# A change to a kernel

A Trainium2 kernel in raw Bass. Each change is traced through the code before it is run; then its result is given, and at the end why.

## The inputs

From the reference program:

~~~python
D_MODEL = 1024
BATCH = 1
SEQ = 256
DEPTH = 2
N_MIXERS = 2
N_HEADS = 16
HEAD_DIM = D_MODEL // N_HEADS
Q_BLOCK = 128
CONV_WIDTH = 3
D_FF = 4 * D_MODEL
PLE_DIM = 256
N_ATTN = (DEPTH + 1) // 2
N_CONV = DEPTH // 2
RMS_EPS = 1e-6
NEG_INF = -1e30
CHUNK = 64
N_A_LAYERS = DEPTH // 2
N_B_LAYERS = DEPTH - N_A_LAYERS
RWKV_HEAD = 64
RWKV_HEADS = D_MODEL // RWKV_HEAD
DECAY_LORA = 64
A_LORA = 64
GATE_LORA = 160
LNX_EPS = 64e-5
DA_HEAD_DIM = 64
DA_HEADS = D_MODEL // (2 * DA_HEAD_DIM)
DA_V_DIM = 2 * DA_HEAD_DIM
ROPE_DIM = DA_HEAD_DIM // 4
ROPE_THETA = 500000.0
SUBLN_EPS = 1e-5
D_FF_2 = ((8 * D_MODEL + 3 * 256 - 1) // (3 * 256)) * 256
NORM_EPS = 1e-6
_drawn_inputs = setup_inputs
def setup_inputs(seed=0):
    out = dict(first_inputs(seed))
    for name, value in second_inputs(seed + 1).items():
        if name != "x":
            out[name + "_2"] = value
    return out
def setup_inputs(seed=0):
    import zlib
    import numpy as np
    out = dict(_drawn_inputs(seed))
    spreads = {}
    factors = {'g_mix_2': 6.025,
     'g_ffn_2': 40.462,
     'rw_w1_2': 24.266,
     'rw_w2_2': 23.449,
     'rw_a0_2': 6.699,
     'rw_k_k_2': 123.078,
     'rw_k_a_2': 4.032,
     'rw_lnx_w_2': 200.0,
     'rw_lnx_b_2': 200.0,
     'kv_g_2': 200.0,
     'k_norm_g_2': 200.0,
     'da_q_norm_g_2': 200.0,
     'da_lam_q1_2': 4.24,
     'da_lam_k1_2': 3.249,
     'da_lam_q2_2': 46.01,
     'da_lam_k2_2': 8.0,
     'da_subln_g_2': 200.0,
     'rw_w0_2': 3.651}
    for name, (base, spread) in spreads.items():
        noise = np.random.default_rng([zlib.crc32(name.encode()), seed]).standard_normal(out[name].shape)
        drawn = base * np.exp(spread * noise) if base else spread * noise
        out[name] = __import__('jax').numpy.asarray(drawn.astype(out[name].dtype))
    for name, factor in factors.items():
        out[name] = (out[name] * factor).astype(out[name].dtype)
    return out
~~~

## The kernel

This version passes the check below. Parts that the changes do not touch are left out, as marked.

~~~python
import concourse.bass as bass
from concourse import mybir
import math
import numpy as np
F32 = mybir.dt.float32
F32R = mybir.dt.float32r
ALU = mybir.AluOpType
ACT = mybir.ActivationFunctionType
AX = mybir.AxisListType
D = 1024
S = 256
NH = 16
NEG = -1.0e30
EM05 = 0.6065306597126334
LAM_INIT = 0.8 - 0.6 * math.exp(-0.3)
C_ID = 0
C_M1 = 128
C_I64 = 192
C_LV = 256
C_SUC = 576
C_SUI = 896
C_BD = 1152
C_CM = 1280
C_DM = 1408
C_TRI = 1536
C_ONE = 1664
C_COS = 1792
C_SIN = 1808
C_N = 1824
def constant_array():
    c = np.zeros((128, C_N), np.float32)
    i = np.arange(128)
    r, q = i[:, None], i[None, :]
    same = (r // 64) == (q // 64)
    c[:, C_ID:C_ID + 128] = np.eye(128)
    r6, q6 = r % 64, np.arange(64)[None, :]
    c[:, C_M1:C_M1 + 64] = (r6 % 2 == 1) & (q6 == r6 - 1)
    c[:, C_I64:C_I64 + 64] = r6 == q6
    c[:, C_SUC:C_SUC + 64] = r6 < q6
    c[:, C_SUC + 64:C_SUC + 128] = r6 <= q6
    for n in range(5):
        m = 2 << n
        c[:, C_LV + 64 * n:C_LV + 64 * (n + 1)] = ((r6 // m) % 2 == 1) & ((q6 // m) == (r6 // m) - 1)
    c[:, C_SUI:C_SUI + 128] = same & (r < q)
    c[:, C_SUI + 128:C_SUI + 256] = same & (r <= q)
    c[:, C_BD:C_BD + 128] = same
    c[:, C_CM:C_CM + 128] = np.where(q > r, np.float32(NEG), 0)
    c[:, C_DM:C_DM + 128] = np.where((q // 64) > (r // 64), np.float32(NEG), 0)
    c[:, C_TRI:C_TRI + 128] = r <= q
    c[:, C_ONE:C_ONE + 128] = 1.0
    inv = np.power(np.float32(500000.0), -np.arange(0, 16, 2, dtype=np.float32) / np.float32(16))
    ang = np.arange(256, dtype=np.float32)[:, None] * inv[None, :].astype(np.float32)
    c[:, C_COS:C_COS + 16] = np.cos(ang).reshape(2, 128, 8).transpose(1, 0, 2).reshape(128, 16)
    c[:, C_SIN:C_SIN + 16] = np.sin(ang).reshape(2, 128, 8).transpose(1, 0, 2).reshape(128, 16)
# ... lines 55 to 62 stand in the diff
    "output_pool": "bv0 bv yp ycp ygp mean0 var0 var1 var2 bg gw ygw",
    "own_dve": "none q4 q c2 ns0 hhd kk tb0 ysum ymean yvar yn yw nq0 rope nl pth z0 rkk",
    "gates_act": "expf lnf explam ft",
    "gates_dve": "gates lam ff gain2",
    "weights_pool": "wa0 first mc md rg",
    "conv_act": "cn cg zc zh",
    "conv_dve": "zp c3 zb cl",
    "inputs_act": "kn ts lf sig pp rn gf gg vna mh ht shsq",
    "inputs_dve": "bo ka kk0 mix mixd mixl mixw mk nat ns one rkm tk vnd xg",
}
SHARED = {name: group for group, names in GROUPS.items() for name in names.split()}
class Signals:
    def __init__(self, nc, table):
        self.nc, self.table, self.sems, self.count = nc, table, {}, {}
    def sem(self, name):
        name = SHARED.get(name, name)
        if self.nc is not None and name not in self.sems:
            self.sems[name] = self.nc.alloc_semaphore("s_" + name)
        return self.sems.get(name)
    def step(self, name, key, by):
        shared = SHARED.get(name, name)
        self.count[shared] = self.count.get(shared, 0) + by
        self.table[(name,) + key] = self.count[shared]
        return self.sem(name), by
    def inc(self, name, *key):
        return self.step(name, key, 1)
    def dma(self, name, *key):
        return self.step(name, key, 16)
    def at(self, name, *key):
        return self.sem(name), self.table[(name,) + key] if self.nc is not None else 1
class Waits:
    def __init__(self, e):
        self.e, self.past = e, {}
    def wait_ge(self, sem, value):
        if sem is not None and self.past.get(sem.name, 0) < value:
            self.past[sem.name] = value
            self.e.wait_ge(sem, value)
class Counting:
    def __getattr__(self, name):
        return self.call
    def call(self, *args, **kw):
        return self
NSPLIT, NSTAGE, NPAR = 6, 4, 2
FG = [512] * 4 + [256, 512]
EDGE = 4
def eighth(units, name):
    return units.first[name] + 7
class Units:
    def __init__(self, A):
        self.src, self.cols, self.gain, self.first = [], [], [], {}
# ... lines 113 to 226 left out
    def add(self, src, cols=D, gain=None, whole=False):
# ... lines 228 to 240 left out
class Memory:
    def __init__(self, nc):
# ... lines 243 to 246 left out
        self.PS = nc.alloc_psum_tensor("PS", [128, 4096], F32)
# ... lines 248 to 253 left out
        self.CC = self.sb("CC", [128, C_N])
# ... lines 255 to 264 left out
        self.ID = self.CC[:, 0:128]
        self.ONES = self.CC[:, C_ONE:C_ONE + 128]
# ... lines 267 to 296 left out
        self.RN, self.KK, self.KN = ar("RN", 5, [128, 2, D]), ar("KK", 6, [128, 2, D]), ar("KN", 12, [128, 2, D])
        self.TS, self.SG, self.AG = ar("TS", 7, [128, 2, D]), ar("SGR", 7, [128, 2, D]), ar("AGR", 8, [128, 2, D])
        self.PI, self.PP, self.PX = ar("PI", 11, [128, 2, D]), ar("PP", 13, [128, 2, D]), ar("PX", 0, [128, 2, D])
        self.TT, self.VN, self.GG = ar("TT", 7, [128, 2, D]), ar("VN", 2, [128, 2, D]), ar("GGR", 3, [128, 2, D])
        self.NS, self.BO, self.PE = sm(320, 32), sm(352, 32), sm(384, 32)
        self.lanes = [self.lane(s) for s in range(4)]
        self.RF = [ar(f"RF{i + 1}", 6, [128, 2, 512]) for i in range(2)]
        self.HF = [ar(f"HF{i + 1}", 8, [128, 2, 512]) for i in range(2)]
        self.QK, self.QS, self.QK2 = ar("QK", 6, [128, 2, D]), ar("QS", 7, [128, 2, D]), ar("QK2", 12, [128, 2, D])
        self.RP = ar("RT", 8, [128, 5, 2 * 16 * 8], F32, 3072)
        self.KT2, self.QT2, self.V2 = ar("KT2", 9, [128, 8, S]), ar("QT2", 10, [128, 8, S]), ar("V2", 11, [128, 2, D])
        self.OQ, self.ON = ar("OQ", 13, [128, S], F32, 2048), ar("ON", 13, [128, S], F32, 4096)
        self.scr = nc.dram_tensor("scr", (16, S), F32).ap()
        self.scr2 = nc.dram_tensor("scr2", (4, D), F32).ap()
    def at(self, name, where, shape, dt=F32):
        return self.nc.alloc_sbuf_tensor_at(name, shape, dt, offset=where)
    def place(self, nbytes):
        o = self.top
        self.top += (nbytes + 31) // 32 * 32
        assert self.top <= self.end, (self.top, self.end)
        return o
    def sb(self, name, shape, dt=F32):
        return self.at(name, self.place(4 * math.prod(shape[1:])), shape, dt)
    def ar(self, name, slot, shape, dt=F32, extra=0):
        return self.at(name, self.arena + slot * self.slot + extra, shape, dt)
    def small(self, lo, n=1):
        return self.SM[:, lo:lo + n]
    def bank(self, b, lo=0, hi=512, p0=0, p1=128):
        return self.PS[p0:p1, b * 512 + lo:b * 512 + hi]
    def pair(self, b):
        return self.PS[:, b * 512:b * 512 + 1024]
    def blocks4(self, b):
        return self.pair(b).rearrange("p (b t) -> p b t", b=4)
    def lane(self, s):
        z = Lane()
        sl = [(0, 1), (11, 13), (4, 7), (9, 10)][s]
        def cut(name, j, extra, shape):
            return self.ar(f"{name}_{s}", sl[j], shape, F32, extra)
        z.T4 = cut("T4", 0, 0, [128, 2, 4, 128])
        z.LG = cut("LG", 0, 4096, [128, 2, 2, 128])
        z.MG = cut("MG", 0, 6144, [128, 2, 2, 128])
        z.XX = cut("XX", 1, 0, [128, 2, 2, 64])
        z.XT = cut("XT", 1, 1024, [128, 2, 2, 64])
        z.Z = cut("Z", 1, 2048, [128, 2, 2, 64])
        z.TC = cut("TC", 1, 0, [128, 3, 64])
        z.AM = cut("AM", 1, 3072, [128, 2, 2, 128])
        z.ET = cut("ET", 1, 3072, [128, 2, 2, 64])
        z.WZ = cut("WZ", 1, 5120, [128, 2, 2, 128])
        z.QT = cut("QT", 1, 7168, [128, 2, 2, 64])
        b0 = (4, 6, 0, 2)[s]
        z.bk, z.s = (b0, b0 + 1), s
        z.two = self.pair(b0).rearrange("p (b x) -> p b x", b=2)
        return z
# ... lines 350 to 355 stand in the diff
    return slice(128 * m, 128 * m + 128)
def tensor_program(e, M, U, sg):
    inc, at = sg.inc, sg.at
    w = Waits(e)
    bank, CC, ID, ONES, SW = M.bank, M.CC, M.ID, M.ONES, M.SW
    XS0, XS1 = M.XS
    def mm(o, l, r, start, stop):
        return e.matmul(o, l, r, start=start, stop=stop, skip_group_check=True)
    def tr(o, x):
        return e.transpose(o, x, ID)
    def busy(n, b, c=C_LV, width=512):
        for _ in range(n):
            mm(bank(b, 0, width), ID, CC[:, c:c + width], True, True)
    def split(i):
        w.wait_ge(*at("lo", i))
        return M.SH[i % NSPLIT], M.SL[i % NSPLIT]
    def whole(i):
        w.wait_ge(*at("hi", i))
        return SW[i % NSPLIT]
    def product(o, x, y, start, stop):
        mm(o, x[0], y[0], start, False)
        mm(o, x[0], y[1], False, False)
        return mm(o, x[1], y[0], False, stop)
    def across(i, xs, k, m, banks, start, stop):
        h, l = split(i)
        for n in range(2):
            c = slice(n * 512, n * 512 + 512)
            t = product(bank(banks[2 * m + n]), [x[:, k, tokens(m)] for x in xs], (h[:, c], l[:, c]), start, stop)
        return t
    def columns(s, us, xs, ks, banks, first, last):
        for i, k in zip(us, ks):
            t = across(i, xs, k, 0, banks, first and k == ks[0], last and k == ks[-1])
            if k == ks[-1] and s:
                t.then_inc(*inc("acc", s))
            across(i, xs, k, 1, banks, first and k == ks[0], last and k == ks[-1]).then_inc(*inc("used", i))
    def columns_end(s, us, xs, ks, banks, first):
        for m in range(2):
            for i, k in zip(us, ks):
                t = across(i, xs, k, m, banks, first and k == ks[0], k == ks[-1])
                if m:
                    t.then_inc(*inc("used", i))
                elif k == ks[-1]:
                    t.then_inc(*inc("acc", s))
    def rows(us, xs, ks, banks, first, last, nblk=8):
        for i, k in zip(us, ks):
            h, l = split(i)
            for f in range(nblk):
                o, c = bank(banks[f // 2], (f % 2) * 256, (f % 2) * 256 + 256), tokens(f)
                t = product(o, (h[:, c], l[:, c]), [x[:, k, :] for x in xs],
# ... lines 405 to 472 left out
    for m in range(2):
        t = mm(bank(5, m * 16, m * 16 + 16), M.FT[:, tokens(m)], CC[0:16, 0:16], True, True)
# ... lines 475 to 478 left out
    mm(bank(6, 0, 128, 0, 16), M.FL[:, 0:16], CC[:, C_TRI:C_TRI + 128], True, True)
    mm(bank(6, 128, 256, 0, 16), M.FL[:, 0:16], ONES, True, False)
    mm(bank(6, 128, 256, 0, 16), M.FL[:, 16:32], CC[:, C_TRI:C_TRI + 128], False, True).then_inc(*inc("gate", 1))
# ... lines 482 to 484 left out
    def attention(a, QT, KT, V, uv, uo):
# ... lines 486 to 507 left out
        for s in range(12):
# ... lines 509 to 516 left out
            if s < 8:
# ... lines 518 to 521 left out
                for qb, (c0, c1) in enumerate(ATTN_BLOCKS):
                    for hl in range(2):
                        t = mm(bank(hl, c0, c1), QT[half(hl), s, tokens(qb)], KT[half(hl), s, 0:c1 - c0], True, True)
# ... lines 525 to 717 left out
    for b in range(4):
        t = mm(bank(4 + b), CC[:, C_SUI + 128:C_SUI + 256], M.SG[:, b // 2, (b % 2) * 512:(b % 2) * 512 + 512], True, True)
# ... lines 720 to 759 left out
    def ob(z, b, lo, n, h):
        return bank(z.bk[b], lo, lo + n, 64 * h, 64 * h + 64)
    NAT = (M.KK, M.RN, M.AG, M.KN)
    def natural(x, p, m, c, h):
        return x[half(c), m, p * 128 + 64 * h:p * 128 + 64 * h + 64]
    def lane_turn(p, z):
        for m in range(2):
            if p < 4:
                w.wait_ge(*(at("gg", 0), at("gg", 1), at("vna"), at("vnd"))[z.s])
            else:
                w.wait_ge(*at("yd" if m else "ya", p - 4))
# ... lines 771 to 773 left out
    def lane_gram(p, z):
        T4 = z.T4
        for m in range(2):
            w.wait_ge(*at("t4", p, m))
        for m, c, h in QUADS:
            mm(ob(z, h, m * 128, 128, c).rearrange("p (x t) -> p x t", x=2), T4[half(h), m, 2, half(c)], T4[half(h), m, 0:2, half(c)], True, True)
        for m, c, h in QUADS:
            t = mm(ob(z, h, 256 + m * 64, 64, c), T4[half(h), m, 0, half(c)], T4[half(h), m, 2, half(c)], True, True)
        t.then_inc(*inc("gram", p, 0))
    def lane_gram2(p, z):
        T4 = z.T4
        w.wait_ge(*at("lgc", p))
        for m, c, h in QUADS:
            t = mm(ob(z, h, m * 128, 128, c).rearrange("p (x t) -> p x t", x=2), T4[half(h), m, 3, half(c)], T4[half(h), m, 0:2, half(c)], True, True)
        t.then_inc(*inc("gram", p, 1))
    def lane_flip(p, z, n):
        if n == 0:
            w.wait_ge(*at("mgc", p))
        w.wait_ge(*at("xx", p, n))
        for m in range(2):
            t = tr(bank(z.bk[0], m * 128, m * 128 + 128), z.XX[:, m, :, :].rearrange("p b j -> p (b j)"))
        t.then_inc(*inc("xflip", p, n))
    def lane_below(p, z, n):
        w.wait_ge(*at("xt", p, n))
        for m, c, h in QUADS:
            t = mm(ob(z, c, m * 64, 64, h), z.LG[half(c), h, m, 0:64], z.XX[half(c), m, h, :], True, True)
        t.then_inc(*inc("below", p, n))
    def lane_grow(p, z, n):
        w.wait_ge(*at("z", p, n))
        if n < 4:
            for m, c, h in QUADS:
                t = mm(ob(z, h, m * 64, 64, c), z.XT[half(h), m, c, :], z.Z[half(h), c, m, :], True, True)
        else:
            for m, c, h in QUADS:
                t = mm(ob(z, m, c * 32, 32, h), z.Z[half(h), c, m, :], z.XT[half(h), m, c, 32:64], True, True)
        t.then_inc(*inc("grown", p, n))
    def lane_input(p, z):
        w.wait_ge(*at("xt5", p, 1))
        w.wait_ge(*at("mgm", p))
        w.wait_ge(*at("vna"))
        w.wait_ge(*at("vnd"))
        for m, c, h in QUADS:
            t = mm(ob(z, c, m * 64, 64, h), z.MG[half(c), h, m, 0:64], natural(M.VN, p, m, c, h), True, True)
        t.then_inc(*inc("input", p))
    def lane_solved(p, z):
        w.wait_ge(*at("am", p))
        w.wait_ge(*at(f"acols{z.s}", p))
        for m, c, h in QUADS:
            t = mm(ob(z, h, m * 128, 128, c), z.XT[half(h), m, c, :], z.AM[half(h), c, m, :], True, True)
        t.then_inc(*inc("solved", p))
    def lane_mix(p, z):
# ... lines 825 to 851 stand in the diff
        w.wait_ge(*at("tc", p, g))
        for h in range(2):
            t = mm(ob(z, c, m * 64, 64, h), z.QT[half(h), c, m, :], z.TC[half(h), g, :], False, True)
        if g == 2:
            t.then_inc(*inc("ydone", p))
    def first_half(m):
        w.wait_ge(*at("ygp", 1))
        w.wait_ge(*at("yd" if m else "ya", 4))
        for k in range(4):
            t = tr(bank(4 + m, k * 128, k * 128 + 128), M.RN[:, m, tokens(k)])
        t.then_inc(*inc("yturned", m))
    for p0 in (0, 4):
        lanes = [(p0 + z.s, z) for z in M.lanes]
        w.wait_ge(*at("nat", 3))
        for step in (lane_gram, lane_gram2) if p0 else (lane_turn, lane_gram, lane_gram2):
            for p, z in lanes:
                step(p, z)
        for n in range(5):
            for p, z in lanes:
                lane_flip(p, z, n)
            for p, z in lanes:
                lane_below(p, z, n)
            for p, z in lanes:
                lane_grow(p, z, n)
        for step in (lane_input, lane_solved, lane_mix):
            for p, z in lanes:
# ... lines 878 to 890 stand in the diff
                first_half(t - 5)
        if not p0:
            lane_turn(7, M.lanes[3])
    uo = U["ro"]
    def quarter(d):
        w.wait_ge(*at("yg", d))
        for m in range(2):
            for k in range(2):
                t = tr(bank(d, m * 256 + k * 128, m * 256 + k * 128 + 128), M.RN[:, m, d * 256 + k * 128:d * 256 + k * 128 + 128])
        t.then_inc(*inc("yturned", d))
    ACC = (6, 7, 4, 5)
    w.wait_ge(*at("ya", 5))
    w.wait_ge(*at("yd", 5))
    for m in range(2):
        w.wait_ge(*at("yl", m))
        t = across(uo, XS0, 0, m, ACC, True, False)
    t.then_inc(*inc("used", uo))
    columns(None, [uo + 1, uo + 2], XS0, [1, 2], ACC, False, False)
    w.wait_ge(*at("ya", 6))
    w.wait_ge(*at("yd", 6))
    quarter(2)
    columns(None, [uo + 3], XS0, [3], ACC, False, False)
    for m in range(2):
        for j in range(4):
            if m == 0 and j == 2:
                w.wait_ge(*at("ya", 7))
                quarter(3)
                w.wait_ge(*at("yl", 3))
            elif m == 0 and j == 0:
                w.wait_ge(*at("yl", 2))
            t = across(uo + 4 + j, XS0, 4 + j, m, ACC, False, j == 3)
            if m:
                t.then_inc(*inc("used", uo + 4 + j))
            elif j == 3:
                t.then_inc(*inc("acc", "ro"))
    def ffn(i, s):
        enter(s, U[f"gu{i}0"], ((0, 1), (6, 7)), (2, 3, 4, 5), False)
        grp = (0, 1, 2, 3)
        u = U[f"gu{i}1"]
        w.wait_ge(*at("hn", s, 0))
        rows(range(u, u + 2), XS0, range(2), grp, True, False)
        turn_h(s, 0, 6, M.HF[i])
        rows([u + 2], XS0, [2], grp, False, False)
        w.wait_ge(*at("hn", s, 1))
        turn_h(s, 1, 7, M.HF[i])
        rows(range(u + 3, u + 6), XS0, range(3, 6), grp, False, False)
        row_scale(s, 4)
        for g in range(1, 6):
            n = FG[g]
# ... lines 940 to 984 left out
def scalar_program(e, M, U, sg):
    inc, at = sg.inc, sg.at
    w = Waits(e)
    bank, pair, blocks4, small = M.bank, M.pair, M.blocks4, M.small
# ... lines 989 to 992 left out
    def copy(o, x, **kw):
        return e.activation(o, x, ACT.Copy, **kw)
# ... lines 995 to 998 left out
    def round_unit(i):
# ... lines 1000 to 1007 left out
        if i in U.tails:
            o, x = M.SW[i % NSPLIT].rearrange("p (k n) -> p k n", k=4), t[:, 0:640].rearrange("p (k n) -> p k n", k=4)
            copy(o[:, :, 0:128], x[:, :, 0:128])
            copy(o[:, :, 128:256].rearrange("p k (r n) -> p k r n", r=4),
                 x[:, :, 128:160].unsqueeze(2).to_broadcast([128, 4, 4, 32])).then_inc(*inc("hi", i))
        elif i in U.whole:
            copy(M.SW[i % NSPLIT][:, 0:cols], t[:, 0:cols]).then_inc(*inc("hi", i))
        else:
            sc = M.GT[:, g:g + 1] if g is not None and g != "f" else 1.0
            copy(M.SH[i % NSPLIT][:, 0:cols], t[:, 0:cols], scale=sc).then_inc(*inc("hi", i))
# ... lines 1018 to 1020 left out
    def split_x(s, m, banks, o=XH0):
        for n, b in enumerate(banks):
            w.wait_ge(*at("turned", s, m, n))
            copy(o[:, HALVES[n], tokens(m)], bank(b).rearrange("p (b t) -> p b t", b=4)).then_inc(*inc("xh", s, m, n))
# ... lines 1025 to 1041 left out
    copy(M.FT[:, :], bank(4, 0, 256, 0, 16)).then_inc(*inc("ft"))
# ... lines 1043 to 1046 left out
    act(M.FE, M.FE, ACT.Ln, bias=1.0).then_inc(*inc("lnf"))
# ... lines 1048 to 1060 left out
    def flip(a, x):
        w.wait_ge(*at("flipped", a, x))
        copy(M.AB[a == "da"][6 + x % 4][:, :], bank(2, 0, 384)).then_inc(*inc("pta", a, x))
    def values(a, V):
        for m in range(2):
            w.wait_ge(*U.result(at, a + "v", m))
            copy(V[:, m, 0:512], bank(4 + 2 * m), scale=small(500 + m)).then_inc(*inc("va", a, m))
    for s, n in enumerate((28, 29, 30, 30, 31, 32, 33, 34, 34, 35, 35)):
        if s >= 3:
            w.wait_ge(*at("pv", "a0", s - 3))
            copy(XH0[:, s - 3, :], bank(3, 0, 256)).then_inc(*inc("oh", "a0", s - 3))
# ... lines 1072 to 1086 left out
    def mlp(i, s, before, banks, P, u):
# ... lines 1088 to 1096 left out
        for g, n in ((1, 19), (2, 35), (3, 51)):
            rounded(u + n)
            for z in range(2):
# ... lines 1100 to 1102 left out
                copy(M.HX[g % 2][0][:, HALVES[z], :], M.HU[:, HALVES[z], :]).then_inc(*inc("hh", s, g, z))
# ... lines 1104 to 1139 left out
    for m in range(2):
        w.wait_ge(*U.result(at, "cv", m))
        w.wait_ge(*at("pw", "cv", 0))
        copy(M.CN[:, m, :], pair(4 + 2 * m), scale=M.S2[:, m:m + 1]).then_inc(*inc("cn", m))
    for m in range(2):
        rounded(122 + m)
        w.wait_ge(*at("cturned", m))
        copy(M.CG[:, :, tokens(m)], pair(4 + 2 * m).rearrange("p (b t) -> p b t", b=8)).then_inc(*inc("cg", m))
    for j in range(8):
# ... lines 1149 to 1151 left out
        copy(M.ZC[:, j, :], M.ZP[:, j, :], scale=small(224 + j)).then_inc(*inc("zc", j))
    for y in range(4):
        bs = slice(2 * y, 2 * y + 2)
        w.wait_ge(*at("zb", y))
        copy(XH1[:, bs, :], M.ZB[:, bs, :]).then_inc(*inc("zh", y))
# ... lines 1157 to 1163 left out
    def shifted(m):
        for n in range(2):
            w.wait_ge(*at("shifted", m, n))
            copy(M.HT[:, HALVES[n], 1 + 128 * m:129 + 128 * m], bank(4 + 2 * m + n).rearrange("p (b t) -> p b t", b=4)).then_inc(*inc("ht", m, n))
# ... lines 1168 to 1177 left out
    def mixed(i, xh):
        for g in range(2):
            w.wait_ge(*at("mix", i, g))
            copy(xh[:, HALVES[g], :], M.XI[:, HALVES[g], :]).then_inc(*inc("mh", i, g))
    rounded(224)
    mixed(0, XH0)
    rounded(226)
    for m in range(2):
        w.wait_ge(*U.result(at, "rk", m))
        copy(M.KN[:, m, :], pair(2 * m)).then_inc(*inc("kn", m))
# ... lines 1188 to 1193 left out
    copy(M.LFA[64:128, :], bank(5, 0, 256, 64, 128)).then_inc(*inc("lf", 1))
# ... lines 1195 to 1197 left out
        for m in range(2):
            w.wait_ge(*(at("used", i) if m else at("gate_in", i)))
            act(o[:, m, :], pair(4 + 2 * m), ACT.Sigmoid).then_inc(*inc("sig", x, m))
    gates_of(0, U["w2b"], M.SG, at("ns", 1))
    mixed(3, M.XV[0])
    rounded(234)
    gates_of(1, U["a2b"], M.AG, at("mixl", 3, 1))
    rounded(235)
    w.wait_ge(*at("cumsum"))
    ps2 = M.PS[:, 2048:4096].rearrange("p (m d) -> p m d", m=2)
    act(M.PI[:, :, :], ps2, ACT.Exp, scale=EM05)
    act(M.PP[:, :, :], ps2, ACT.Exp, scale=-EM05).then_inc(*inc("pp"))
    rounded(237)
    w.wait_ge(*at("tk"))
    for m in range(2):
        w.wait_ge(*U.result(at, "rr", m))
        copy(M.RN[:, m, :], pair(2 * m)).then_inc(*inc("rn", m))
    rounded(239)
    w.wait_ge(*at("used", U["g1"] + 1))
    for o in range(2):
        act(M.GF[:, o, :], bank(4 + o, 0, 256), ACT.Sigmoid).then_inc(*inc("gf", o))
    rounded(241)
    for m in range(2):
        w.wait_ge(*U.result(at, "g2", m))
        copy(M.GG[:, m, :], pair(4 + 2 * m)).then_inc(*inc("gg", m))
    rounded(249)
    w.wait_ge(*U.result(at, "rv", 0))
    copy(M.VN[:, 0, :], pair(0)).then_inc(*inc("vna"))
    def lane_turned(p, z):
        for m in range(2):
            w.wait_ge(*at("t4p", p, m))
            copy(z.T4[:, m, :, :].rearrange("p x t -> p (x t)"), bank(z.bk[m])).then_inc(*inc("t4", p, m))
    def lane_gram(p, z):
        w.wait_ge(*at("xm", p))
        copy(z.LG[:, :, :, :].rearrange("p b m t -> p b (m t)"), z.two[:, :, 0:256]).then_inc(*inc("lgc", p))
    def lane_gram2(p, z):
        w.wait_ge(*at("gram", p, 1))
        copy(z.MG[:, :, :, :].rearrange("p b m t -> p b (m t)"), z.two[:, :, 0:256]).then_inc(*inc("mgc", p))
    def lane_flip(p, z, n):
        w.wait_ge(*at("xflip", p, n))
        copy(z.XT[:, :, :, :].rearrange("p m c i -> p (m c i)"), bank(z.bk[0], 0, 256)).then_inc(*inc("xt", p, n))
    def lane_grown(p, z):
        w.wait_ge(*at("grown", p, 4))
        for hl in range(2):
            r = slice(64 * hl, 64 * hl + 32)
            copy(z.XT[r, :, :, 32:64], z.two[:, :, 0:64][r].rearrange("p m (c i) -> p m c i", c=2)).then_inc(*inc("xt5", p, hl))
    def lane_input(p, z):
        w.wait_ge(*at("input", p))
        copy(z.AM[:, :, :, 64:128], z.two[:, :, 0:128].rearrange("p c (m x) -> p c m x", m=2)).then_inc(*inc("am", p))
# ... lines 1247 to 1255 stand in the diff
            t = copy(M.RN[0:64, :, p * 128 + 64 * h:p * 128 + 64 * h + 64], bank(z.bk[0], 0, 128, 64 * h, 64 * h + 64).rearrange("p (m v) -> p m v", m=2))
        t.then_inc(*inc("ya", p))
    def finish(d):
        w.wait_ge(*at("ycp" if d < 2 else "yc", d))
        c = slice(256 * d, 256 * d + 256)
        act(M.KN[:, :, c], M.RN[:, :, c], ACT.Square).then_inc(*inc("yq", d))
    for p0 in (0, 4):
        lanes = [(p0 + z.s, z) for z in M.lanes]
        if not p0:
            for p, z in lanes:
                lane_turned(p, z)
        for step in (lane_gram, lane_gram2):
            for p, z in lanes:
                step(p, z)
        for n in range(5):
            for p, z in lanes:
                lane_flip(p, z, n)
# ... lines 1273 to 1279 stand in the diff
            lane_y(*lanes[t])
            if t and not p0:
                lane_turned(3 + t, M.lanes[t - 1])
            if t == 1 and p0:
                for m in range(2):
                    w.wait_ge(*at("yturned", m))
                    copy(XH0[:, 0:4, tokens(m)], bank(4 + m).rearrange("p (b t) -> p b t", b=4)).then_inc(*inc("yh", m))
        if not p0:
            lane_turned(7, M.lanes[3])
    finish(2)
    finish(3)
    for d in (2, 3):
        rounded(248 + 2 * d)
        w.wait_ge(*at("yturned", d))
        copy(XH0[:, 2 * d:2 * d + 2, :].rearrange("p b (m t) -> p b m t", m=2), bank(d).rearrange("p (m b t) -> p b m t", m=2, b=2)).then_inc(*inc("yh", d))
    def ffn(i, s, u):
        for m in range(2):
            rounded(u + 1 + m)
            split_x(s, m, (6, 7) if m else (0, 1))
        rounded(u + 6)
        squares(s)
        rounded(u + 8)
        w.wait_ge(*at("rt", s))
        for m in range(2):
            w.wait_ge(*U.result(at, s, m))
            act(M.RF[i][:, m, :], bank(2 + 2 * m), ACT.Silu, scale=small(500 + m)).then_inc(*inc("rf", s, m))
        for m in range(2):
            rounded(u + 13 + m)
            split_x(s + "h", m, (6 + m,), M.HX[0][0])
        for g in range(1, 6):
            nb = FG[g] // 128
            rounded(u + 7 + 12 * g)
            w.wait_ge(*at("gs", s, g))
            act(M.HR[:, 0:nb, :], M.HR[:, 0:nb, :], ACT.Silu).then_inc(*inc("silu", s, g))
            w.wait_ge(*at("hu", s, g))
            copy(M.HX[g % 2][0][:, 0:nb, :], M.HU[:, 0:nb, :]).then_inc(*inc("hh", s, g))
    preload(ACT.Silu)
    ffn(0, "f0", 254)
    for m in range(2):
        rounded(325 + m)
        split_x("da", m, (2 * m, 2 * m + 1))
    rounded(330)
    squares("da")
    rounded(336)
    w.wait_ge(*at("rt", "da"))
    for g, s, qk, b0, n in ((0, "da", M.QK, 4, 336), (1, "dq", M.QK2, 0, 344)):
        rounded(n)
        for m in range(2):
            w.wait_ge(*U.result(at, s, m))
# ... lines 1329 to 1331 left out
            copy(qk[:, m, :], pair(b0 + 2 * m), scale=small(500 + m)).then_inc(*inc("qk", g, m))
    w.wait_ge(*at("gain2"))
    for g, dt, n in ((0, M.KT2, (344, 345)), (1, M.QT2, (348, 348))):
        for m in range(2):
            rounded(n[m])
            w.wait_ge(*at("qturned", g, m))
            copy(dt[:, :, tokens(m)], pair(2 * m).rearrange("p (b t) -> p b t", b=8), scale=M.GT[:, 81 + g:82 + g]).then_inc(*inc("dt", g, m))
    preload(ACT.Exp)
    for s, n in enumerate((349, 350, 351, 351, 352, 353, 354, 355, 355, 356, 356, 356)):
        if s >= 4:
            w.wait_ge(*at("oturned", s - 4))
            copy(XH0[:, s - 4, :], bank(2, 0, 256)).then_inc(*inc("oh", "da", s - 4))
# ... lines 1344 to 1358 left out
def vector_program(e, M, U, sg):
    inc, at = sg.inc, sg.at
    w = Waits(e)
    bank, pair, blocks4, small, CC = M.bank, M.pair, M.blocks4, M.small, M.CC
    XH0, XL0 = M.XS[0]
    done = [0]
    def tt(o, x, y, op):
        return e.tensor_tensor(o, x, y, op)
# ... lines 1367 to 1377 left out
    def low(i):
# ... lines 1379 to 1381 left out
        if g is None or g == "f":
            rest(l[:, c], t[:, c], h[:, c]).then_inc(*inc("lo", i))
        else:
            stt(l[:, c], t[:, c], M.GT[:, g:g + 1], h[:, c].bitcast(F32), ALU.mult, ALU.subtract).then_inc(*inc("lo", i))
# ... lines 1386 to 1518 left out
    def chain(s, before, banks, m, r, by=None):
# ... lines 1520 to 1673 left out
    KN, KK, RN, AG, TT = M.KN, M.KK, M.RN, M.AG, M.TT
# ... lines 1675 to 1684 left out
    for m in range(2):
        w.wait_ge(*at("kn", m))
        tt(KK[:, m, :], KN[:, m, :], row(R_KK)[:, :], ALU.mult).then_inc(*inc("kk0", m))
# ... lines 1688 to 1700 left out
    lows(232)
    mix(3, M.XV)
    for m in range(2):
        w.wait_ge(*at("sig", 1, 1))
        stt(RN[:, m, :], AG[:, m, :], 1.0, row(R_KA)[:, :], ALU.subtract, ALU.mult).then_inc(*inc("ka", m))
    lows(235)
    w.wait_ge(*at("ka", 1))
    stt(KN[:, :, :], RN[:, :, :], 1.0, KN[:, :, :], ALU.add, ALU.mult).then_inc(*inc("tk"))
    tt(AG[:, :, :], AG[:, :, :], KK[:, :, :], ALU.mult).then_inc(*inc("tb0"))
    lows(239)
    w.wait_ge(*at("rn", 0))
    w.wait_ge(*at("rn", 1))
    w.wait_ge(*at("tk"))
    tt(TT[:, :, :], RN[:, :, :], KN[:, :, :], ALU.mult).then_inc(*inc("rkk"))
    w.wait_ge(*at("pp"))
    tt(KN[:, :, :], KN[:, :, :], M.PI[:, :, :], ALU.mult).then_inc(*inc("nat", 0))
    tt(RN[:, :, :], RN[:, :, :], M.PP[:, :, :], ALU.mult).then_inc(*inc("nat", 1))
    lows(240)
    for c in range(2):
        w.wait_ge(*at("px1", c))
    w.wait_ge(*at("px"))
    w.wait_ge(*at("tb0"))
    stt(KK[:, :, :], KK[:, :, :], -1.0, M.PX[:, :, :], ALU.mult, ALU.mult).then_inc(*inc("nat", 2))
    tt(AG[:, :, :], AG[:, :, :], M.PI[:, :, :], ALU.mult).then_inc(*inc("nat", 3))
    w.wait_ge(*at("rkk"))
    for m in range(2):
        lows(243 + m)
        tt(TT[:, m, :], TT[:, m, :], row(R_RK)[:, :], ALU.mult).then_inc(*inc("rkm", m))
    w.wait_ge(*at("rkm", 1))
    e.tensor_reduce(M.BO, TT[:, :, :].rearrange("p m (h d) -> p (m h) d", d=64), AX.X, ALU.add).then_inc(*inc("bo"))
    lows(249)
    w.wait_ge(*U.result(at, "rv", 1))
    e.tensor_copy(M.VN[:, 1, :], pair(2)).then_inc(*inc("vnd"))
    def m4(c, n):
        return CC[:, c:c + n].unsqueeze(1).unsqueeze(1).to_broadcast([128, 2, 2, n])
    def lane_gram(p, z):
        w.wait_ge(*at("gram", p, 0))
        w.wait_ge(*at("scr2"))
        tt(z.XX[:, :, :, :].rearrange("p m b j -> p b m j"), z.two[:, :, 256:384].rearrange("p b (m j) -> p b m j", m=2), m4(C_M1, 64), ALU.mult).then_inc(*inc("xm", p))
        w.wait_ge(*at("xm", p))
        tt(z.XX[:, :, :, :], z.XX[:, :, :, :], m4(C_I64, 64), ALU.add).then_inc(*inc("xx", p, 0))
    def lane_below(p, z, n):
        w.wait_ge(*at("below", p, n))
        tt(z.Z[:, :, :, :], z.two[:, :, 0:128].rearrange("p c (m j) -> p c m j", m=2), m4(C_LV + 64 * n, 64), ALU.mult).then_inc(*inc("z", p, n))
    def lane_grow(p, z, n):
        xp = z.XX[:, :, :, :].rearrange("p m b j -> p b m j")
        w.wait_ge(*at("grown", p, n))
        tt(xp, xp, z.two[:, :, 0:128].rearrange("p b (m j) -> p b m j", m=2), ALU.add).then_inc(*inc("xx", p, n + 1))
    def lane_input(p, z):
# ... lines 1750 to 1757 stand in the diff
        ts(z.TC[:, g, :], bank(z.bk[g % 2], 256 + 64 * (g // 2), 320 + 64 * (g // 2)), small(384 + 8 * g + p), ALU.mult).then_inc(*inc("tc", p, g))
    def lane_y(p, z):
        w.wait_ge(*at("ydone", p))
        for h in range(2):
            t = e.tensor_copy(RN[64:128, :, p * 128 + 64 * h:p * 128 + 64 * h + 64], bank(z.bk[1], 0, 128, 64 * h, 64 * h + 64).rearrange("p (m v) -> p m v", m=2))
        t.then_inc(*inc("yd", p))
    def finish(d, step):
        c = slice(256 * d, 256 * d + 256)
        y, y2 = RN[:, :, c].rearrange("p m (h v) -> p m h v", v=64), RN[:, :, c]
        def stat(base):
            return small(base, 32).rearrange("p (m h) -> p m h", m=2)[:, :, 4 * d:4 * d + 4]
        def each(x):
            return x.unsqueeze(3).to_broadcast([128, 2, 4, 64])
        mean, var = stat(416), stat(448)
        if step == 0:
            w.wait_ge(*at("ya", 2 * d + 1))
            w.wait_ge(*at("yd", 2 * d + 1))
            e.tensor_reduce(mean, y, AX.X, ALU.add).then_inc(*inc("ysum", d))
        elif step == 1:
            w.wait_ge(*at("ysum", d))
            ts(mean, mean, 1.0 / 64, ALU.mult).then_inc(*inc("ymean", d))
        elif step == 2:
            w.wait_ge(*at("ymean", d))
            tt(y, y, each(mean), ALU.subtract).then_inc(*inc("yc", d))
        elif step == 3:
            w.wait_ge(*at("yq", d))
            e.tensor_reduce(var, M.KN[:, :, c].rearrange("p m (h v) -> p m h v", v=64), AX.X, ALU.add).then_inc(*inc("yvar", d))
        elif step == 4:
            w.wait_ge(*at("yvar", d))
            ts(var, var, 1.0 / 64, ALU.mult, 64e-5, ALU.add).then_inc(*inc("yv", d))
        elif step == 5:
            w.wait_ge(*at("gw", d))
            w.wait_ge(*at("yc", d))
            tt(AG[:, :, c], y2, KK[:, :, c], ALU.mult).then_inc(*inc("yw", d))
        elif step == 6:
            w.wait_ge(*at("yp", d))
            w.wait_ge(*at("yw", d))
            g4 = AG[:, :, c].rearrange("p m (h v) -> p m h v", v=64)
            tt(g4, g4, each(var), ALU.mult).then_inc(*inc("yn", d))
        else:
            w.wait_ge(*at("bg", d))
            w.wait_ge(*at("yn", d))
            tt(y2, AG[:, :, c], M.VN[:, :, c], ALU.add).then_inc(*inc("yg", d))
    def first_low(m):
        w.wait_ge(*at("yh", m))
        rest(XL0[:, 0:4, tokens(m)], bank(4 + m).rearrange("p (b t) -> p b t", b=4), XH0[:, 0:4, tokens(m)]).then_inc(*inc("yl", m))
    for p0 in (0, 4):
        lanes = [(p0 + z.s, z) for z in M.lanes]
        def finish_first(step):
            if p0:
                for d in range(2):
                    finish(d, step)
        finish_first(0)
        for p, z in lanes:
            lane_gram(p, z)
        for n in range(5):
            for p, z in lanes:
                lane_below(p, z, n)
            if n < 4:
                for p, z in lanes:
                    lane_grow(p, z, n)
        for p, z in lanes:
            lane_input(p, z)
        finish_first(3)
        for p, z in lanes:
            lane_mix(p, z)
        for t in range(7):
            for g in range(3):
                if 0 <= t - g < 4:
                    lane_state(*lanes[t - g], g)
            if t > 4 and p0:
                first_low(t - 5)
            if t > 2:
                lane_y(*lanes[t - 3])
    for step in (0, 1, 2):
        for d in (2, 3):
            finish(d, step)
    for d in (2, 3):
        for step in (5, 3, 4):
            finish(d, step)
    for d in (2, 3):
        lows(246 + 2 * d)
        for step in (6, 7):
            finish(d, step)
# ... lines 1842 to 1845 left out
    def add(s, before, m, scaled=False):
# ... lines 1847 to 1959 left out
def gpsimd_program(e, M, U, sg):
    inc, at = sg.inc, sg.at
    w = Waits(e)
    small, CC = M.small, M.CC
    def tt(o, x, y, op):
        return e.tensor_tensor(o, x, y, op)
# ... lines 1966 to 1979 left out
    for c in (0, 256):
        e.tensor_copy(M.MD[:, c:c + 128], CC[:, C_DM:C_DM + 128])
    e.memset(M.MD[:, 128:256], 0.0).then_inc(*inc("md"))
    w.wait_ge(*at("qg"))
    for g in range(2):
        for x, (g0, c0) in enumerate(((0, C_COS), (8, C_SIN), (8, C_COS), (0, C_SIN))):
            t = tt(M.RG[:, g, x, :].rearrange("p (m j) -> p m j", m=2), CC[:, c0:c0 + 16].rearrange("p (m j) -> p m j", m=2),
# ... lines 1987 to 1992 left out
    cm = CC[:, C_CM:C_CM + 128].unsqueeze(1).to_broadcast([128, NH, 128])
# ... lines 1994 to 2032 left out
    def bonus(d):
        c = slice(256 * d, 256 * d + 256)
        v = M.VN[:, :, c].rearrange("p m (h v) -> p m h v", v=64)
        bo = M.BO.rearrange("p (m h) -> p m h", m=2)[:, :, 4 * d:4 * d + 4]
        w.wait_ge(*at("outs", 2 * d + 1))
# ... lines 2038 to 2041 left out
        tt(M.VN[:, :, c], M.VN[:, :, c], M.PR[R_LB % NPAR][:, c].unsqueeze(1).to_broadcast([128, 2, 256]), ALU.add).then_inc(*inc("bv", d))
        w.wait_ge(*at("bv", d))
        tt(M.VN[:, :, c], M.VN[:, :, c], M.GG[:, :, c], ALU.mult).then_inc(*inc("bg", d))
# ... lines 2045 to 2059 left out
    def centre(d):
# ... lines 2061 to 2068 left out
        tt(M.AG[:, :, c], M.RN[:, :, c], M.KK[:, :, c], ALU.mult).then_inc(*inc("ygw", d))
    def finish(d):
        c = slice(256 * d, 256 * d + 256)
        var = stat(448, d)
        g4 = M.AG[:, :, c].rearrange("p m (h v) -> p m h v", v=64)
# ... lines 2074 to 2082 left out
        tt(M.RN[:, :, c], M.AG[:, :, c], M.VN[:, :, c], ALU.add).then_inc(*inc("ygp", d))
    def mask(c, n):
        return CC[:, c:c + n].unsqueeze(1).unsqueeze(1).to_broadcast([128, 2, 2, n])
    def masks_r(p, z):
        w.wait_ge(*at("lgc", p))
        tt(z.LG[:, :, :, 64:128], z.LG[:, :, :, 64:128], mask(C_SUC + 64, 64), ALU.mult).then_inc(*inc("lgm", p))
    def masks_k(p, z):
        w.wait_ge(*at("mgc", p))
        tt(z.MG[:, :, :, :], z.MG[:, :, :, :], mask(C_SUC, 128), ALU.mult).then_inc(*inc("mgm", p))
    for d0 in (0, 2):
        for z in M.lanes:
            masks_r(2 * d0 + z.s, z)
        for z in M.lanes:
            masks_k(2 * d0 + z.s, z)
        if d0:
            for step in (centre, finish):
                step(0)
                step(1)
# ... lines 2101 to 2125 left out
def sync_program(e, M, U, sg, A, out):
    inc, at, dma = sg.inc, sg.at, sg.dma
# ... lines 2128 to 2137 left out
    def load_unit(i):
        t, x = M.ST[i % NSTAGE], U.src[i]
        if i >= NSTAGE:
            w.wait_ge(*at("hi" if i - NSTAGE in U.whole else "lo", i - NSTAGE))
# ... lines 2142 to 2148 left out
    load("ident", (), M.CC[:, 0:128], A["consts"][:, 0:128])
# ... lines 2150 to 2153 left out
    load("consts", (), M.CC[:, 128:C_N], A["consts"][:, 128:C_N])
# ... lines 2155 to 2214 left out
    def head_columns(p, z):
        for c in range(2):
            for hl in range(2):
                load(f"acols{z.s}", (p,), z.AM[half(hl), c, :, 0:64], M.KK[half(c), :, p * 128 + 64 * hl:p * 128 + 64 * hl + 64])
# ... lines 2219 to 2221 left out
    for z in M.lanes:
# ... lines 2223 to 2225 left out
    for z in M.lanes:
# ... lines 2227 to 2235 left out
    M = Memory(nc)
# ... lines 2237 to 2284 left out
~~~

## The check

Each version is built for the chip and then run in the instruction-level simulator with its race detector on. The run must end, and the outputs must be finite and agree with the reference within bounds. A version can fail by a data race, a semaphore race, a deadlock, NaN or inf, wrong values, a read of memory that it has not written, or a refusal by the build. The simulator fills memory that was never written with NaN and refuses most reads of bytes that still belong to an earlier tile. The race detector takes semaphore waits and drains, with what follows from them, as order. Queue order serves between TensorE's matmuls and transposes, except in the row-tile case below; on another engine it does not order a compute instruction's write after an earlier compute instruction's read, whatever the distance. It also counts as data races, when nothing orders them, two engines on one PSUM bank and 32-partition quadrant, reads included; two matmuls from different row tiles of one tiling mode into one bank and quadrant; and two Pool instructions in which different Q7 cores both read or both write the same 16 partitions, the cores being counted from each operand's start partition. A wait on an engine's compute instruction covers its earlier compute instructions. Most reads of SBUF or PSUM bytes last written under another tensor's name are refused, padding included.

## Change 1, to the kernel above

~~~diff
--- before.py
+++ after.py
@@ -55,8 +55,8 @@
     return c
 GROUPS = {
     "scan_pe": "t4p gram xflip below grown input solved mixed outs state ydone",
-    "scan_act": "lgc mgc t4 xt xt5 am wz ee ya",
-    "scan_dve": "xm xx z lb qtl tc yd",
+    "scan_act": "lgc mgc t4 xt xt5 am wz ya",
+    "scan_dve": "xm xx z lb qtl ee tc yd",
     "masks_pool": "lgm mgm",
     "output_act": "yq yh",
     "output_dve": "yc yv yg yl",
@@ -350,6 +350,8 @@
 def half(x):
     return slice(64 * x, 64 * x + 64)
 QUADS = [(m, c, h) for m in range(2) for c in range(2) for h in range(2)]
+EARLIER = [q for q in QUADS if q[:2] != (1, 1)]
+LATER = [q for q in QUADS if q[:2] != (0, 0)]
 HALVES = (slice(0, 4), slice(4, 8))
 ATTN_BLOCKS = ((0, 128), (128, 384))
 def tokens(m):
@@ -825,27 +827,27 @@
         w.wait_ge(*at("wz", p))
         w.wait_ge(*at("lb", p))
         w.wait_ge(*at("lgm", p))
-        for m, c, h in QUADS:
-            t = mm(ob(z, c, m * 128, 128, h), z.WZ[half(c), h, m, 0:64], z.LG[half(c), h, m, :], True, True)
+        for m, c, h in LATER:
+            lo = 64 if (m, c) == (1, 1) else 0
+            t = mm(ob(z, c, m * 128 + lo, 128 - lo, h), z.WZ[half(c), h, m, 0:64], z.LG[half(c), h, m, lo:128], True, True)
         t.then_inc(*inc("mixed", p))
+    def lane_sums(p, z):
+        w.wait_ge(*at("ee", p))
+        for m, c, h in EARLIER:
+            mm(ob(z, c, 256 + m * 64, 64, h), natural(M.AG, p, m, c, h), z.WZ[half(c), h, m, 64:128], m == 0, False)
+        for m, c, h in EARLIER:
+            t = mm(ob(z, c, 256 + m * 64, 64, h), natural(M.KN, p, m, c, h), natural(M.VN, p, m, c, h), False, m == 0)
+        t.then_inc(*inc("outs", p))
     def lane_outputs(p, z):
-        w.wait_ge(*at("ee", p))
-        for m, c, h in QUADS:
-            mm(ob(z, c, 256 + m * 64, 64, h), natural(M.AG, p, m, c, h), z.WZ[half(c), h, m, 64:128], m == 0, False)
-        for m, c, h in QUADS:
-            mm(ob(z, c, 256 + m * 64, 64, h), natural(M.KN, p, m, c, h), natural(M.VN, p, m, c, h), False, m == 0)
         for m, c, h in QUADS:
             mm(ob(z, c, m * 64, 64, h), z.LG[half(c), h, m, 64:128], z.WZ[half(c), h, m, 64:128], False, False)
         for m, c, h in QUADS:
-            t = mm(ob(z, c, m * 64, 64, h), z.MG[half(c), h, m, 64:128], natural(M.VN, p, m, c, h), False, False)
-        t.then_inc(*inc("outs", p))
+            mm(ob(z, c, m * 64, 64, h), z.MG[half(c), h, m, 64:128], natural(M.VN, p, m, c, h), False, False)
     def lane_state(p, z, g):
         m, c = g // 2, g % 2
         w.wait_ge(*at("tc", p, g - 1))
         for h in range(2):
-            mm(ob(z, c, 256 + m * 64, 64, h), z.ET[half(h), m, c, :], z.TC[half(h), g - 1, :], False, False)
-        for h in range(2):
-            t = mm(ob(z, c, 256 + m * 64, 64, h), CC[half(h), C_I64:C_I64 + 64], z.TC[half(h), g - 1, :], False, True)
+            t = mm(ob(z, c, 256 + m * 64, 64, h), z.ET[half(h), m, c, :], z.TC[half(h), g - 1, :], False, True)
         t.then_inc(*inc("state", p, g))
     def lane_carry(p, z, g):
         m, c = (g + 1) // 2, (g + 1) % 2
@@ -878,13 +880,15 @@
                 step(p, z)
         for t in range(7):
             if t < 4:
-                lane_outputs(*lanes[t])
+                lane_sums(*lanes[t])
             for g in range(3):
                 if 0 <= t - 1 - g < 4:
                     p, z = lanes[t - 1 - g]
-                    lane_carry(p, z, g)
                     if g < 2:
                         lane_state(p, z, g + 1)
+                    lane_carry(p, z, g)
+            if t < 4:
+                lane_outputs(*lanes[t])
             if t > 3 and not p0:
                 lane_turn(t, M.lanes[t - 4])
             if t > 4 and p0:
@@ -1247,9 +1251,6 @@
     def lane_solved(p, z):
         w.wait_ge(*at("solved", p))
         copy(z.WZ[:, :, :, :].rearrange("p b m x -> p b (m x)"), z.two[:, :, 0:256]).then_inc(*inc("wz", p))
-    def lane_mix(p, z):
-        w.wait_ge(*at("qtl", p))
-        copy(z.ET[:, :, :, :].rearrange("p m c k -> p c m k"), z.two[:, :, 0:256].rearrange("p c (m x) -> p c m x", m=2)[:, :, :, 0:64]).then_inc(*inc("ee", p))
     def lane_y(p, z):
         w.wait_ge(*at("ydone", p))
         for h in range(2):
@@ -1273,7 +1274,7 @@
             if p0 and n == 3:
                 finish(0)
                 finish(1)
-        for step in (lane_grown, lane_input, lane_solved, lane_mix):
+        for step in (lane_grown, lane_input, lane_solved):
             for p, z in lanes:
                 step(p, z)
         for t in range(4):
@@ -1750,8 +1751,9 @@
         e.tensor_copy(z.LG[:, :, :, 0:64], AG[:, :, p * 128:p * 128 + 128].rearrange("p m (h x) -> p h m x", h=2)).then_inc(*inc("lb", p))
     def lane_mix(p, z):
         w.wait_ge(*at("mixed", p))
-        tt(z.QT[:, :, :, :], z.two[:, :, 0:256].rearrange("p c (m x) -> p c m x", m=2)[:, :, :, 64:128],
-           z.T4[:, :, 1, :].rearrange("p m (c i) -> p c m i", c=2), ALU.add).then_inc(*inc("qtl", p))
+        mixed = z.two[:, :, 0:256].rearrange("p c (m x) -> p c m x", m=2)
+        tt(z.QT[:, :, :, :], mixed[:, :, :, 64:128], z.T4[:, :, 1, :].rearrange("p m (c i) -> p c m i", c=2), ALU.add).then_inc(*inc("qtl", p))
+        tt(z.ET[:, :, :, :].rearrange("p m c k -> p c m k"), mixed[:, :, :, 0:64], m4(C_I64, 64), ALU.add).then_inc(*inc("ee", p))
     def lane_state(p, z, g):
         w.wait_ge(*(at("state", p, g) if g else at("outs", p)))
         w.wait_ge(*at("decay"))
~~~

### Trace

1. Hunks in order.
- GROUPS: `ee` moves from `scan_act` to `scan_dve`.
- New lists: `EARLIER` drops (m,c)=(1,1) and `LATER` drops (0,0).
- PE `lane_mix` runs over `LATER`, and (1,1) writes only its upper 64 columns.
- `lane_outputs` is split. `lane_sums` (columns 256 and up) now carries `outs`; `lane_outputs` (columns 0 to 127) has no wait and no increment.
- `lane_state` loses its identity matmuls.
- The PE loop becomes sums, then state before carry, then outputs.
- ACT `lane_mix` and its call are removed.
- DVE `lane_mix` gains the `ET` write, with `C_I64` added and `ee` incremented.

2. `ee` moves group. Does every increment on it come from one engine? The only producer is now DVE `.then_inc(*inc("ee", p))`, and the group is `scan_dve`. Its one printed reader, `lane_sums`, looks it up by name. This is consistent.

3. `LATER` leaves bank z.bk[0], columns 0:128 unwritten by the mixing matmuls. Who wrote them? `lane_solved` writes `ob(z, h, m * 128, 128, c)` for all quads, so columns 0:256 of both banks hold finite solved data. DVE reads that stale block into QT(c=0,m=0) and ET(m=0,c=0), and reads columns 128:192 of bank 1 into ET(1,1). Consumers: `lane_carry` with g=0,1,2 uses (m,c)=(0,1),(1,0),(1,1) of QT. `lane_state` with g=1,2 uses (0,1),(1,0) of ET. None of the stale blocks is used, so values survive here.

4. ET now holds E+I. The old code added `ET.T @ TC` and `I.T @ TC`; the new one uses `(ET+I).T @ TC`. `C_I64` is set where r%64 equals q, so it is identity in each half. Operands: one PSUM input, one SBUF broadcast, output fp32 in SBUF, legal for VectorE. ET overlays AM at offset 3072; `lane_solved` read AM on PE before `mixed`, and DVE waits for `mixed`. This closes.

5. Accumulation bits. `lane_sums` for lane 0 (banks 4 and 5): (0,0) starts in bank 4, (0,1) starts in bank 5, and (1,0) follows in bank 4 without start, so it overwrites cleared columns. The start clears bits over the whole bank on the written quadrants, as the Trainium skill's PSUM page says, so the later `lane_outputs` at columns 0:128 with start False overwrites once and then accumulates. The missing (1,1) sum at bank 5, column 320 is never read: `tc` reads banks `g % 2` at 256, 256 and 320 of bank 4. Arithmetic holds.

6. Order around `outs`. The old code put `outs` on the last MG matmul, so it covered every PE write to the lane's banks up to that point. Now, at t=0:
- PE: `lane_sums` of lane 0 ends with `t.then_inc(*inc("outs", p))`.
- PE: no g satisfies `0 <= t - 1 - g`, so `lane_outputs(*lanes[0])` issues next with no wait, writing banks 4 and 5, columns 0:128, all partitions.
- DVE: `lane_state(p,z,0)` waits `at("outs", p)` and `decay`, then reads `bank(z.bk[0], 256, 320)`, which is bank 4, all partitions.
Can anything order the two? DVE waits only for the count at `lane_sums`. The shared `scan_pe` count is recorded at that increment, and `lane_outputs` adds none. PE waits for nothing from this DVE read before `lane_outputs`; its `tc(p, 0)` wait comes in the t=1 trip. So PE writes bank 4 while DVE may read bank 4 in the same quadrants. The PSUM page calls this a collision even at disjoint columns, and the check counts it. The suspicion stands.

7. Middle trip, t=2. Before `lane_outputs(lane 2)` PE waits `tc` of lane 1 at g=0 and of lane 0 at g=1. DVE order at its t=1 is lane 1 g=0, lane 0 g=1; lane 2 g=0 comes in its t=2 trip. Neither wait covers `tc(lane 2, 0)`. At t=3 the same holds for lane 3. Every lane has the overlap.

8. State before carry. At t=1, lane 0: `lane_state(p,z,1)` writes bank 5 at 256 and increments `state`. Then `lane_carry(p,z,0)` waits `tc(p,0)`, already met, and writes (m,c)=(0,1), bank 5, columns 0:64. DVE `lane_state(p,z,1)` waits `state(p,1)` and reads bank 5, 256:320. The carry is after the increment, so a second unordered pair exists. For g=1, state(2) and carry(1) both use bank 4, the same shape. At g=2 there is no following state, and `ydone` covers the carry.

9. Row tiles. `lane_outputs` for c=1, h=0 uses rows 64:128 into bank 5, partitions 0:64. `lane_state(p,z,1)` for h=0 uses rows 0:64 into the same bank and partitions. PE's wait is on `tc(p,0)`, which DVE reached after `outs`, now before the outputs. The old `outs` covered both; the PSUM page says different row tiles need ordering. This is a third unordered pair.

10. VN. `lane_outputs` reads `natural(M.VN, ...)`. Pool `bonus(d)` waits `at("outs", 2 * d + 1)` and later writes VN columns 256d to 256d+255 in place. At the increment, outputs of lane 2d+1 have not run. Lines 2038 to 2041 are left out and might hold a further wait, so this pair is left open; the verdict does not need it.

11. Removed ACT `lane_mix`: its wait on `qtl` goes with it. ACT next waits `ydone`, which PE raises after `ee`, so `lane_y` remains ordered. No wait cycle appears: sums need `ee`, states need `tc`, and `tc` needs `outs` or `state`, all issued earlier.

12. Weighing. Values and progress hold on paper. The earliest fault is lane 0's unguarded `lane_outputs` in bank 4 against the DVE read released by `outs`; it is unordered whatever the timing. The state/carry pair and row-tile pair follow. The forecast is a data race through a PSUM bank conflict.

Verdict before the run: it fails with a data race (chance of passing: 3 in 100).

### Result

The version failed with a data race.

~~~text
PsumBankConflict: PSUM bank conflict (core 0): DVE READ(PS) and the earlier PE WRITE(PS) both use PSUM bank 4, partitions 0-31, and nothing orders them: the earlier instruction is PE instruction #4700 and engine DVE is only synchronized with PE instructions through #4687.
Prior Instruction I-10934 :  PE Matmult out=[dt.float32@PS_set+2112:[[4096, 64], [1, 64]]] in=[dt.float32@VN_171_set+1024:[[2048, 64], [1, 64]], dt.float32@MG_0_175_set+192:[[512, 64], [1, 64]]] start_tensor_calc=False stop_tensor_calc=False tile_size=(64, 64) tile_position=(0, 0) 
Current Instruction I-4763 : DVE TensorScalarPtr wait:S[s_decay]>=64 out=[dt.float32@TC_0_179_set:[[192, 128], [1, 64]]] in=[dt.float32@PS_set+2304:[[4096, 128], [1, 64]], dt.float32@SM_76_set+384:[[740, 128], [1, 1]]] op0=AluOpType.mult reverse0=False op1=AluOpType.bypass reverse1=False apply_transpose=False is_tensor_scalar_addr=False is_scalar_tensor_tensor=False is_tensor_tensor_scan=False negate_second_output=False  update:S[s_scan_dve]++1
~~~

## Trying a fix

Step 6: PE #4700, `lane_outputs`' MG matmul for (1,0,0) at PS+2112, is the thirteenth after `outs` (#4687); DVE reads PS+2304, also bank 4. Steps 8 to 10 share the slip. `outs` must cover the outputs, ordering row tiles too; `state` must cover the carry.

~~~diff
--- before.py
+++ after.py
@@ -837,11 +837,11 @@
             mm(ob(z, c, 256 + m * 64, 64, h), natural(M.AG, p, m, c, h), z.WZ[half(c), h, m, 64:128], m == 0, False)
         for m, c, h in EARLIER:
-            t = mm(ob(z, c, 256 + m * 64, 64, h), natural(M.KN, p, m, c, h), natural(M.VN, p, m, c, h), False, m == 0)
-        t.then_inc(*inc("outs", p))
+            mm(ob(z, c, 256 + m * 64, 64, h), natural(M.KN, p, m, c, h), natural(M.VN, p, m, c, h), False, m == 0)
     def lane_outputs(p, z):
         for m, c, h in QUADS:
             mm(ob(z, c, m * 64, 64, h), z.LG[half(c), h, m, 64:128], z.WZ[half(c), h, m, 64:128], False, False)
         for m, c, h in QUADS:
-            mm(ob(z, c, m * 64, 64, h), z.MG[half(c), h, m, 64:128], natural(M.VN, p, m, c, h), False, False)
+            t = mm(ob(z, c, m * 64, 64, h), z.MG[half(c), h, m, 64:128], natural(M.VN, p, m, c, h), False, False)
+        t.then_inc(*inc("outs", p))
     def lane_state(p, z, g):
         m, c = g // 2, g % 2
@@ -885,7 +885,7 @@
                 if 0 <= t - 1 - g < 4:
                     p, z = lanes[t - 1 - g]
+                    lane_carry(p, z, g)
                     if g < 2:
                         lane_state(p, z, g + 1)
-                    lane_carry(p, z, g)
             if t < 4:
                 lane_outputs(*lanes[t])
~~~

DVE's first read and the states now follow every output through `outs` and `tc`; each carry precedes its `state` increment. The trimmed matmuls, the folded identity and the sums ahead of earlier lanes' states stay. The new order of `outs` among `scan_pe` counts closes no cycle, since PE trip t needs only `tc` from DVE trip t-1. Left-out waits on `AM` or `ee` remain a small risk, so a pass is likely. Chance of passing: 88 in 100.

The patched version passed the check.

The pass bears out that, with both hunks applied, putting each lane's output matmuls before `outs` removes the fault. It does not show that they "must" come first: a wait by PE on `tc(p, 0)` before `lane_outputs` would also order the reported pair. The patched version was not run on a chip. It cures the reported fault. It gives up releasing DVE before the outputs and state before carry. The carry hunk was not tested alone. "PE trip t needs only `tc`" is false: `lane_sums` waits `ee`, `lane_turn` `ya` and `yd`. "Each carry" excludes g=2, covered by `ydone`. Step 10 left its pair open, so counting it as the same slip is a guess.

## Why change 1 failed

The deciding rule, in the check and the Trainium skill's PSUM page, is that two engines may not use one bank and quadrant unordered, even at disjoint columns. Before the change, `outs` on the last MG matmul held DVE's read behind every output, and the carry came ahead of the next `state` increment. A chip would be harmed when the accesses overlap: the page reports `PSUM_COLLISION` and wrong read data.

The trace in hindsight. Step 6 decided it, naming the lane, bank and columns before the run. The message confirms only that pair. The state/carry pair of step 8 and the row-tile pair of step 9 follow from the printed code but were not run separately. The patched version has neither: carry precedes the next `state` increment, and `outs` covers the outputs before DVE raises `tc(p,0)`. Its pass also fits step 3's finding that the stale QT and ET blocks are unused, and step 5's accumulation account, in the simulator. Step 10 rested on left-out Pool lines and stays open for the failing version; in the patched version `outs` again follows the VN reads.

To carry over. When a completion increment is moved ahead of some matmuls, list every later PE write to the same PSUM bank and quadrants, and check that each access which the increment releases on another engine, read or write, is ordered before or after each of those writes, even at disjoint columns.
